# Two-layer encoder: half-step feed-forwards around gated grid and banded attention

A Trainium2 kernel in Tile, and a series of changes to it. Each change is traced through the code, then its result is given.

Each of two layers runs a feed-forward, a mixing block with two attention branches (`sw` and `na`) and a second feed-forward, with the fp32 operands of its matrix products split into two float32r parts. PE runs in code order under `manual_schedule`, and the code order is made by a virtual clock: matmul groups call `tick`, and `defer` queues transposes, attention fronts and output steps in `later` by time. In `mix`, `ORDER` interleaves projections with fronts; a front computes scores and the softmax, `turn` transposes the probabilities `P_LAG` ticks later, and `back` multiplies by the values `V_LAG` ticks after that. ScalarE and VectorE evacuate PSUM and split operands, GpSimd shares the softmax with them and builds the `na` biases, and the scheduler inserts their semaphores. Slots of the tags `S`, `qk`, `sc`, `g` and others are handed on when the last access of the earlier tile is done.

## The inputs

The reference program's inputs, by name, type and shape:

~~~text
x: float32 [1, 256, 1024]
ffn1_norm: float32 [2, 1024]
ffn1_w_gate: float32 [2, 1024, 2816]
ffn1_w_up: float32 [2, 1024, 2816]
ffn1_w_down: float32 [2, 2816, 1024]
mix_norm: float32 [2, 1024]
w_in: float32 [2, 1024, 4352]
b_gate: float32 [2, 2048]
na_q_norm: float32 [2, 64]
na_k_norm: float32 [2, 64]
na_rpb: float32 [2, 8, 15, 31]
sw_q_norm: float32 [2, 64]
sw_k_norm: float32 [2, 64]
sw_sink: float32 [2, 8]
t5_rel_table: float32 [32, 8]
w_branch_na: float32 [2, 512, 1024]
w_branch_sw: float32 [2, 512, 1024]
w_out: float32 [2, 1024, 1024]
ffn2_norm: float32 [2, 1024]
ffn2_w_gate: float32 [2, 1024, 2816]
ffn2_w_up: float32 [2, 1024, 2816]
ffn2_w_down: float32 [2, 2816, 1024]
~~~

## The kernel

This version passes the check below.

~~~python
import math
from contextlib import ExitStack
import numpy as np
import concourse.bass as bass
import concourse.tile as tile
from concourse import mybir
from concourse.masks import make_identity
from concourse._compat import with_exitstack
F32 = mybir.dt.float32
F32R = mybir.dt.float32r
I32 = mybir.dt.int32
BF16 = mybir.dt.bfloat16
AF = mybir.ActivationFunctionType
ALU = mybir.AluOpType
AX = mybir.AxisListType
PSUM = bass.MemoryType.PSUM
DRAM = bass.MemoryType.DRAM
P = 128
D = 1024
S = 256
L = 2
FF = 2816
T = S // P
KD = D // P
FC = 256
NFC = FF // FC
NH = 8
DH = 64
GW = 64
ROWS = S // GW
NRC = 31
NRR = 15
HB = NRR * NRC
T2W = 5 * NRC + GW
EPS = 1e-6
NEG = -1e30
RING = 6
RAW = 4
LAG = 3
H_LAG, NORM_LAG, QK_LAG, P_LAG, V_LAG, M_LAG = 7.4, 4, 22.5, 10, 7.5, 8
ORDER = ("Q0 Q1 K0 K1 q1 q0 k0 a5 k1 a0 a4 v0 a0 a5 v1 a2 g0 a4 a0 g1 a0 a4 g2 a0 g3 a0 a6 g4 a5 g5 a1 "
         "g6 a0 g7")
FMIN = -3.0e38
IN_W = 4352
@with_exitstack
def hybrid_encoder(ctx, tc, x, gains, w_gu1, w_d1, w_in, b_gate, qk_gain, rpb, sink, t5,
                   w_bna, w_bsw, w_out, w_gu2, w_d2, c_mask, c_hot, c_band, out):
    nc = tc.nc
    const = ctx.enter_context(tc.tile_pool(name="const", bufs=1))
    ring = ctx.enter_context(tc.tile_pool(name="ring", bufs=1))
    act = ctx.enter_context(tc.tile_pool(name="act", bufs=1))
    small = ctx.enter_context(tc.tile_pool(name="small", bufs=4))
    ps_g = ctx.enter_context(tc.tile_pool(name="ps_g", bufs=2, space=PSUM))
    ps_acc = ctx.enter_context(tc.tile_pool(name="ps_acc", bufs=1, space=PSUM))
    ps_tp = ctx.enter_context(tc.tile_pool(name="ps_tp", bufs=2, space=PSUM))
    dram = ctx.enter_context(tc.tile_pool(name="dram", bufs=1, space=DRAM))
    gain = const.tile([P, 3 * L, KD], F32, name="gain")
    nc.scalar.dma_start(gain, gains)
    xs = []
    for t in range(T):
        xt = act.tile([P, D], F32, name=f"x{t}", tag=f"x{t}")
        for h in range(2):
            nc.sync.dma_start(xt[:, h * 512:(h + 1) * 512], x[t * P:(t + 1) * P, h * 512:(h + 1) * 512])
        xs.append(xt)
    ident = const.tile([P, P], F32, name="ident")
    make_identity(nc, ident)
    ident_r = const.tile([P, P], F32R, name="ident_r")
    nc.vector.tensor_copy(ident_r, ident)
    warm = const.tile([P, 1], F32, name="warm")
    nc.scalar.activation(warm, ident[:, :1], AF.Silu)
    qkg = const.tile([P, L, 4], F32, name="qkg")
    nc.gpsimd.dma_start(qkg, qk_gain)
    for g in (0, 2):
        nc.vector.scalar_tensor_tensor(qkg[:, :, g + 1], qkg[:, :, g + 1], 1.0 / math.sqrt(DH), qkg[:, :, g],
                                       op0=ALU.mult, op1=ALU.mult)
    mask = const.tile([P, GW], F32, name="mask")
    nc.gpsimd.dma_start(mask, c_mask)
    snk = const.tile([P, L * NH], F32, name="snk")
    nc.gpsimd.dma_start(snk, bass.AP(tensor=sink.tensor, offset=sink.offset, ap=[[0, P], [1, L * NH]]))
    def load(src, nk, n, tag="raw"):
        raw = ring.tile([P, 2, 512], F32, name="raw", tag="raw", bufs=RAW)
        wh = ring.tile([P, 2, 512], F32R, name="wh", tag="wh", bufs=RING)
        wl = ring.tile([P, 2, 512], F32R, name="wl", tag="wl", bufs=RING)
        r, h, lo = (w[:, :nk, :n] for w in (raw, wh, wl))
        nc.sync.dma_start(r, src)
        nc.scalar.activation(h, r, AF.Copy)
        nc.vector.tensor_tensor(lo, r, h.bitcast(F32), ALU.subtract)
        return wh, wl
    def columns(w, l, c0, n, nk=KD):
        return [load(w[l, 2 * i * P:(2 * i + 2) * P, c0:c0 + n].rearrange("(k p) n -> p k n", p=P), 2, n)
                for i in range(nk // 2)]
    def rows(w, l, k):
        return load(w[l, k * P:(k + 1) * P, :].rearrange("p (h n) -> p h n", h=2), 2, 512)
    now = [0.0]
    later = []
    def defer(lag, key, fn):
        later.append((now[0] + lag, len(later), key, fn))
        later.sort(key=lambda e: e[0])
    def need(*keys):
        for e in [e for e in later if e[2] in keys]:
            later.remove(e)
            e[3]()
    def tick(cost):
        now[0] += cost
        while later and later[0][0] <= now[0]:
            later.pop(0)[3]()
    def three(ps, xh, xl, wh, wl, first, last):
        nc.tensor.matmul(ps, xh, wh, start=first, stop=False)
        nc.tensor.matmul(ps, xh, wl, start=False, stop=False)
        nc.tensor.matmul(ps, xl, wh, start=False, stop=last)
    def rsqrt(v, n):
        y = small.tile([P, 24], F32, name="rs_y", tag="rs_y")[:, :n]
        a = small.tile([P, 24], F32, name="rs_a", tag="rs_a")[:, :n]
        nc.vector.tensor_scalar(y.bitcast(I32), v.bitcast(I32), -0.5, float(0x5F3759DF),
                                op0=ALU.mult, op1=ALU.add)
        if n == 1:
            for _ in range(3):
                nc.gpsimd.tensor_tensor(a, y, y, ALU.mult)
                nc.gpsimd.tensor_tensor(a, a, v, ALU.mult)
                nc.gpsimd.tensor_scalar(a, a, -0.5, 1.5, op0=ALU.mult, op1=ALU.add)
                last = nc.gpsimd.tensor_tensor(y, y, a, ALU.mult)
            rstd_done[0] = last
            return y
        for _ in range(3):
            nc.vector.scalar_tensor_tensor(a, y, -0.5, y, op0=ALU.mult, op1=ALU.mult)
            nc.vector.tensor_tensor(a, a, v, ALU.mult)
            nc.vector.scalar_tensor_tensor(y, a, 1.5, y, op0=ALU.add, op1=ALU.mult)
        return y
    def flipped(ap):
        step, n = ap.ap[-1]
        return bass.AP(tensor=ap.tensor, offset=ap.offset + step * (n - 1), ap=[*ap.ap[:-1], [-step, n]])
    def split_to(hi, lo, src):
        nc.scalar.activation(hi, src, AF.Copy)
        nc.vector.tensor_tensor(lo, src, hi.bitcast(F32), ALU.subtract)
    rstd_done = [None]
    xT = [None] * T
    rstd = [None] * T
    def norm(t, n):
        xh = act.tile([P, KD, P], F32R, name=f"xh{t}", tag=f"xh{t}")
        xl = act.tile([P, KD, P], F32R, name=f"xl{t}", tag=f"xl{t}")
        for half in range(2):
            tp = ps_tp.tile([P, 4, P], F32, name="tp", tag="tp")
            for i in range(4):
                k = 4 * half + i
                nc.tensor.transpose(tp[:, i, :], xs[t][:, k * P:(k + 1) * P], ident)
            xg = act.tile([P, 4, P], F32, name="xg", tag="xg", bufs=2)
            nc.vector.tensor_tensor(
                xg, tp, gain[:, n, 4 * half:4 * half + 4].unsqueeze(2).to_broadcast([P, 4, P]), ALU.mult)
            split_to(xh[:, 4 * half:4 * half + 4, :], xl[:, 4 * half:4 * half + 4, :], xg)
        xT[t] = (xh, xl)
        junk = act.tile([P, D], BF16, name="junk", tag="xg", bufs=2)
        ssq = small.tile([P, 1], F32, name="ssq", tag="ssq")
        nc.scalar.activation(junk, xs[t], AF.Square, accum_out=ssq)
        v = small.tile([P, 1], F32, name="ms", tag="ms")
        nc.vector.tensor_scalar(v, ssq, 1.0 / D, EPS, op0=ALU.mult, op1=ALU.add)
        rstd[t] = rsqrt(v, 1)
    def project(t, pieces, n):
        need(("norm", t))
        ps = ps_g.tile([P, 512], F32, name="g", tag="g")
        xh, xl = xT[t]
        for k in range(KD):
            wh, wl = pieces[k // 2]
            three(ps[:, :n], xh[:, k, :], xl[:, k, :], wh[:, k % 2, :n], wl[:, k % 2, :n], k == 0, k == KD - 1)
            tick(n / 512)
        return ps
    ACC = ((("pt", 1), ("po", 1)), (("sc", 2), ("sc", 2)))
    def out_rows(get, nk, w, l, groups, scale, after):
        acc = [[ps_acc.tile([P, 512], F32, name="acc", tag=tag, bufs=n) for tag, n in pair] for pair in ACC]
        k0 = 0
        for g in (*[1] * (nk - sum(groups)), *groups):
            pieces = [(k, *rows(w, l, k)) for k in range(k0, k0 + g)]
            k0 += g
            for t in range(T):
                for k, wh, wl in pieces:
                    xh, xl = get(t, k)
                    for d in range(2):
                        three(acc[t][d], xh, xl, wh[:, d, :], wl[:, d, :], k == 0, k == nk - 1)
                        tick(1)
                if k0 == nk:
                    for d in range(2):
                        xd = xs[t][:, d * 512:(d + 1) * 512]
                        nc.vector.scalar_tensor_tensor(xd, acc[t][d], scale, xd, op0=ALU.mult, op1=ALU.add)
                    after(t)
    def ffn(l, n, w_gu, w_d, after):
        with tc.tile_pool(name="ffn", bufs=1) as fp:
            hs = {}
            tps = {}
            def turn(c, t, hh):
                if t == 0:
                    tps[c] = ps_tp.tile([P, 2, 2, P], F32, name="tp", tag="tp")
                tp = tps[c]
                for i in range(2):
                    nc.tensor.transpose(tp[:, i, t, :], hh[:, i * P:(i + 1) * P], ident)
                if t == T - 1:
                    hi = fp.tile([P, 2, 2, P], F32R, name="hi", tag="hi", bufs=NFC)
                    lo = fp.tile([P, 2, 2, P], F32R, name="lo", tag="lo", bufs=NFC)
                    split_to(hi, lo, tp)
                    hs[c] = (hi, lo)
            for c in range(NFC):
                pieces = columns(w_gu, l, c * 512, 512)
                for t in range(T):
                    ps = project(t, pieces, 512)
                    sg = fp.tile([P, FC], F32, name="sg", tag="sg", bufs=2)
                    nc.scalar.activation(sg, ps[:, :FC], AF.Silu, scale=rstd[t])
                    hh = fp.tile([P, FC], F32, name="hh", tag="hh", bufs=2)
                    nc.vector.scalar_tensor_tensor(hh, ps[:, FC:], rstd[t], sg, op0=ALU.mult, op1=ALU.mult)
                    defer(H_LAG, ("h", c), lambda c=c, t=t, hh=hh: turn(c, t, hh))
            def get(t, k):
                need(("h", k // 2))
                return [h[:, k % 2, t, :] for h in hs[k // 2]]
            out_rows(get, FF // P, w_d, l, (4,), 0.5, after)
    vec_d = dram.tile([NH, 511], F32, name="vec_d")
    def relative():
        hot = act.tile([P, 512], F32, name="hot", tag="xg", bufs=2)[:32, :511]
        nc.gpsimd.dma_start(hot, c_hot)
        vec = act.tile([P, 512], F32, name="vec", tag="xg", bufs=2)[:NH, :511]
        nc.gpsimd.dma_start(vec, c_band)
        table = small.tile([32, NH], F32, name="table", tag="table", bufs=1)
        nc.gpsimd.dma_start(table, t5)
        ps = ps_acc.tile([P, 512], F32, name="t5", tag="po")[:NH, :511]
        nc.tensor.matmul(ps, table, hot, start=True, stop=True)
        nc.vector.tensor_tensor(vec, ps, vec, ALU.add)
        nc.gpsimd.dma_start(vec_d, vec)
    def mix(l, n, after):
        with tc.tile_pool(name="mix", bufs=1) as mp:
            def normed(ps, t, nh, dst):
                w = nh * DH
                z = mp.tile([P, 512], F32, name="z", tag="z", bufs=2)[:, :w]
                nc.scalar.activation(z, ps[:, :w], AF.Copy, scale=rstd[t])
                sq = act.tile([P, 512], F32, name="sq", tag="xg", bufs=2)[:, :w]
                nc.scalar.activation(sq, z, AF.Square)
                v = small.tile([P, 8], F32, name="hv", tag="hv")[:, :nh]
                nc.vector.tensor_reduce(v, sq.rearrange("p (h d) -> p h d", h=nh), AX.X, ALU.add)
                nc.vector.tensor_scalar(v, v, 1.0 / DH, EPS, op0=ALU.mult, op1=ALU.add)
                r = rsqrt(v, nh)
                nc.vector.tensor_tensor(dst, z.rearrange("p (h d) -> p h d", h=nh),
                                        r.unsqueeze(2).to_broadcast([P, nh, DH]), ALU.mult)
            def queries(key, ps, t, qT):
                qn = act.tile([P, NH, DH], F32, name="qn", tag="xg", bufs=2)
                normed(ps, t, NH, qn)
                qs = mp.tile([P, NH, 2, DH], F32R, name="qs", tag="qk", bufs=2)
                split_to(qs[:, :, 0, :], qs[:, :, 1, :], qn)
                def turn():
                    for half in range(2):
                        tp = ps_tp.tile([P, 4, P], F32R, name="tp", tag="tp")
                        for j in range(4):
                            nc.tensor.transpose(tp[:, j, :], qs[:, 4 * half + j].rearrange("p two d -> p (two d)"),
                                                ident_r)
                        nc.scalar.activation(qT[:, 4 * half:4 * half + 4, t * P:(t + 1) * P], flipped(tp), AF.Copy)
                defer(QK_LAG, key, turn)
            def keys(key, ps, t, nh, g, kh, kl):
                kn = mp.tile([P, NH, 2, DH], F32, name="kn", tag="qk", bufs=2)
                normed(ps, t, nh, kn[:, :nh, 0, :])
                nc.gpsimd.tensor_copy(kn[:, :nh, 1, :], kn[:, :nh, 0, :])
                gk = qkg[:, l, g:g + 1]
                def turn():
                    for h0 in range(0, nh, 4):
                        m = min(4, nh - h0)
                        tp = ps_tp.tile([P, 4, P], F32, name="tp", tag="tp")
                        for j in range(m):
                            nc.tensor.transpose(tp[:, j, :], kn[:, h0 + j].rearrange("p two d -> p (two d)"), ident)
                        hi = kh[:, h0:h0 + m, t * P:(t + 1) * P]
                        nc.scalar.activation(hi, tp[:, :m, :], AF.Copy, scale=gk)
                        nc.vector.scalar_tensor_tensor(kl[:, h0:h0 + m, t * P:(t + 1) * P], tp[:, :m, :], gk,
                                                       hi.bitcast(F32), op0=ALU.mult, op1=ALU.subtract)
                defer(QK_LAG, key, turn)
            def values(hi, lo, ps, t):
                nc.scalar.activation(hi, ps, AF.Copy, scale=rstd[t])
                nc.vector.scalar_tensor_tensor(lo, ps, rstd[t], hi.bitcast(F32), op0=ALU.mult, op1=ALU.subtract)
            def attend(name, ins, qT, kh, kl, kidx, bias_of, vcol, ready, oT, sink_l=None):
                oh, ol = oT
                po = [None, None]
                with tc.issue_after(rstd_done[0].ins):
                    bias = [bias_of(0), bias_of(1)]
                def front(h):
                    need(*ins)
                    if h + 2 < NH:
                        bias.append(bias_of(h + 2))
                    b = bias.pop(0)
                    ps = ps_acc.tile([P, T, S], F32, name="sc", tag="sc", bufs=2)
                    S_ = mp.tile([P, T, S], F32, name="S", tag="S", bufs=LAG)
                    mx = small.tile([P, T], F32, name="mx", tag="mx")
                    sm = small.tile([P, T], F32, name="sm", tag="sm")
                    for t in range(T):
                        for i, k in enumerate((kh, kl)):
                            nc.tensor.matmul(ps[:, t, :], qT[:, h, t * P:(t + 1) * P], k[:, kidx(h), :],
                                             start=i == 0, stop=i == 1)
                    for t in range(T):
                        nc.vector.tensor_tensor_reduce(S_[:, t, :], ps[:, t, :], b(t), 1.0, FMIN,
                                                       ALU.add, ALU.max, mx[:, t:t + 1])
                    if sink_l is None:
                        nc.vector.tensor_scalar(mx, mx, -1.0, None, op0=ALU.mult)
                    else:
                        sk = snk[:, sink_l * NH + h:sink_l * NH + h + 1]
                        nc.vector.tensor_scalar(mx, mx, sk, -1.0, op0=ALU.max, op1=ALU.mult)
                    for t in range(T):
                        nc.scalar.activation(S_[:, t, :], S_[:, t, :], AF.Exp, bias=mx[:, t:t + 1],
                                             accum_out=sm[:, t:t + 1])
                    if sink_l is not None:
                        es = small.tile([P, T], F32, name="es", tag="es")
                        nc.scalar.activation(es, mx, AF.Exp, bias=sk)
                        nc.vector.tensor_tensor(sm, sm, es, ALU.add)
                    nc.vector.reciprocal(sm, sm)
                    nc.gpsimd.tensor_tensor(S_, S_, sm.unsqueeze(2).to_broadcast([P, T, S]), ALU.mult)
                    defer(P_LAG, (name, h, 0), lambda: turn(h, S_))
                def turn(h, S_):
                    tp = ps_acc.tile([P, T, T, P], F32, name="pt", tag="pt")
                    for t in range(T):
                        for kt in range(T):
                            nc.tensor.transpose(tp[:, kt, t, :], S_[:, t, kt * P:(kt + 1) * P], ident)
                    ph = mp.tile([P, T, T, P], F32R, name="ph", tag="ph", bufs=2)
                    pl = mp.tile([P, T, T, P], F32R, name="pl", tag="pl", bufs=2)
                    split_to(ph, pl, tp)
                    defer(V_LAG, (name, h, 1), lambda: back(h, ph, pl))
                def back(h, ph, pl):
                    assert ready()
                    if h % 2 == 0:
                        po[0] = ps_acc.tile([P, 2, T, P], F32, name="po", tag="po")
                        po[1] = mp.tile([P, T, P], F32, name="o", tag="o", bufs=2)
                    for kt in range(T):
                        for i, p in enumerate((ph, pl)):
                            nc.tensor.matmul(po[0][:, h % 2], vcol(kt, h), p[:, kt], start=kt + i == 0,
                                             stop=kt + i == 2)
                    a, b = (0, DH) if h % 2 == 0 else (DH, 0)
                    o, ov = po[1], flipped(po[0][:, h % 2])
                    nc.scalar.activation(o[a:a + DH], ov[b:b + DH], AF.Copy)
                    nc.vector.tensor_tensor(o[a:a + DH], o[a:a + DH], ov[a:a + DH], ALU.add)
                    if h % 2:
                        split_to(oh[:, h // 2], ol[:, h // 2], o)
                for h in range(NH):
                    yield lambda h=h: front(h)
            def pair(name, tag, shape):
                both = mp.tile([P, 2, *shape], F32R, name=name, tag=tag)
                return both[:, 0], both[:, 1]
            sqT = mp.tile([P, NH, S], F32R, name="sqT", tag="sq")
            skT = pair("skT", "sk", [2, S])
            sv = mp.tile([P, T, 2, 3 * DH], F32R, name="sv")
            qT = mp.tile([P, NH, S], F32R, name="qT")
            kT = (mp.tile([P, NH, S], F32R, name="kh", tag="kh"), mp.tile([P, NH, S], F32R, name="kl"))
            va = mp.tile([P, T, NH, P], F32R, name="va")
            oB = pair("oB", "oB", [4, T, P])
            oA = pair("oA", "sq", [4, T, P])
            gate = [mp.tile([P, T, 2, 512], F32, name=f"gate{br}") for br in range(2)]
            chunk = {}
            def unit(c0, n, t):
                if c0 not in chunk:
                    chunk[c0] = columns(w_in, l, c0, n)
                return project(t, chunk[c0], n)
            def sw_kv(t):
                ps = unit(2048, 256, t)
                keys(f"K{t}", ps, t, 2, 3, *skT)
                v = ps[:, P:2 * P].rearrange("p (h d) -> p h d", h=2)
                values(sv[:, t, :, :DH], sv[:, t, :, DH:2 * DH], v, t)
                nc.gpsimd.tensor_copy(sv[:, t, :, 2 * DH:], sv[:, t, :, :DH])
            def na_v(t):
                v = unit(1024, 512, t).rearrange("p (j e d) -> p j e d", j=4, e=2)
                w = va[:, t].rearrange("p (j e) (c d) -> p j e c d", e=2, c=2)
                for e in range(2):
                    values(w[:, :, e, e, :], w[:, :, e, 1 - e, :], v[:, :, e, :], t)
            def gates(t, c):
                bb = mp.tile([P, 512], F32, name="bb", tag="bb")
                nc.sync.dma_start(bb, bass.AP(tensor=b_gate.tensor, offset=b_gate.offset + (l * 4 + c) * 512,
                                              ap=[[0, P], [1, 512]]))
                g = gate[c // 2][:, t, c % 2, :]
                nc.vector.scalar_tensor_tensor(g, unit(2304 + c * 512, 512, t), rstd[t], bb, op0=ALU.mult, op1=ALU.add)
                nc.scalar.activation(g, g, AF.Tanh, scale=0.5)
            def sw_bias(h):
                b = mp.tile([P, 384], F32, name="t5b", tag="t5b", bufs=2)
                nc.gpsimd.dma_start(b, bass.AP(tensor=vec_d.tensor, offset=vec_d.offset + h * 511, ap=[[1, P], [1, 384]]))
                return lambda t: b[:, P - t * P:P - t * P + S]
            def na_bias(h):
                t2 = mp.tile([P, T2W], F32, name="t2", tag="t2", bufs=2)
                for r in range(2):
                    nc.gpsimd.dma_start(
                        t2[r * GW:(r + 1) * GW],
                        bass.AP(tensor=rpb.tensor,
                                offset=rpb.offset + (l * NH + h) * HB + (4 + r) * NRC + 15 - (GW - 1),
                                ap=[[1, GW], [1, T2W]]))
                b = mp.tile([P, T, ROWS, GW], F32, name="b", tag="b", bufs=3)
                base = t2[:, :]
                src = bass.AP(tensor=base.tensor, offset=base.offset + 2 * NRC,
                              ap=[base.ap[0], [-2 * NRC, T], [NRC, ROWS], [1, GW]])
                nc.gpsimd.tensor_tensor(b, src, mask[:, None, None, :].to_broadcast([P, T, ROWS, GW]), ALU.add)
                return lambda t: b[:, t].rearrange("p r c -> p (r c)")
            sw = attend("sw", ("Q0", "Q1", "K0", "K1"), sqT, *skT, lambda h: h // 4, sw_bias,
                        lambda kt, h: sv[:, kt, h // 4, h % 2 * DH:h % 2 * DH + P], lambda: True, oB, sink_l=l)
            na = attend("na", ("q0", "q1", "k0", "k1"), qT, *kT, lambda h: h, na_bias,
                        lambda kt, h: va[:, kt, h, :], lambda: "v1" in done, oA)
            step = {
                "Q": lambda t: queries(f"Q{t}", unit(1536, 512, t), t, sqT),
                "K": sw_kv,
                "q": lambda t: queries(f"q{t}", unit(0, 512, t), t, qT),
                "k": lambda t: keys(f"k{t}", unit(512, 512, t), t, NH, 1, *kT),
                "v": na_v,
                "g": lambda i: gates(i % 2, i // 2),
            }
            done = set()
            heads = iter([*[(sw, h) for h in range(NH)], *[(na, h) for h in range(NH)]])
            due = 0
            for token in ORDER.split():
                if token[0] == "a":
                    it, h = next(heads)
                    due = max(due, now[0] + int(token[1:]))
                    defer(due - now[0], ("front", it is na, h), next(it))
                else:
                    step[token[0]](int(token[1:]))
                    done.add(token)
            need(*[("front", True, h) for h in range(NH)])
            def branch(br, acc, t, pieces, ks):
                oh, ol = (oA, oB)[br]
                for k in ks:
                    wh, wl = pieces[k // 2]
                    for stage in range(2):
                        need((("na", "sw")[br], 2 * k, stage), (("na", "sw")[br], 2 * k + 1, stage))
                    three(acc, oh[:, k, t, :], ol[:, k, t, :], wh[:, k % 2, :], wl[:, k % 2, :], k == 0, k == 3)
                    tick(1)
            def gated(br, acc, t, d):
                g = gate[br][:, t, d, :]
                nc.vector.scalar_tensor_tensor(g, g, 1.0, acc, op0=ALU.add, op1=ALU.mult)
            def local(d):
                pieces = columns(w_bsw, l, d * 512, 512, 4)
                for t in range(T):
                    acc = ps_g.tile([P, 512], F32, name="g", tag="g")
                    branch(1, acc, t, pieces, range(4))
                    gated(1, acc, t, d)
            mT = [[act.tile([P, KD, P], F32R, name=f"x{p}{t}", tag=f"x{p}{t}") for p in "hl"] for t in range(T)]
            def merge(t, d):
                tp = ps_tp.tile([P, 4, P], F32, name="tp", tag="tp")
                for j in range(4):
                    nc.tensor.transpose(tp[:, j, :], gate[0][:, t, d, j * P:(j + 1) * P], ident)
                split_to(*(m[:, 4 * d:4 * d + 4, :] for m in mT[t]), tp)
            def grid(d):
                pieces = columns(w_bna, l, d * 512, 512, 4)
                acc = [ps_acc.tile([P, 512], F32, name="br", tag="sc", bufs=2) for _ in range(T)]
                for ks in ((0, 1, 2), (3,)):
                    for t in range(T):
                        branch(0, acc[t], t, pieces, ks)
                for t in range(T):
                    gated(0, acc[t], t, d)
                    g = gate[0][:, t, d, :]
                    nc.vector.tensor_tensor(g, g, gate[1][:, t, d, :], ALU.add)
                    defer(M_LAG, ("merge", t, d), lambda t=t: merge(t, d))
            for d in range(2):
                local(d)
                grid(d)
            def get(t, k):
                need(("merge", t, k // 4))
                return [m[:, k, :] for m in mT[t]]
            out_rows(get, KD, w_out, l, (4, 4), 0.5, after)
    def store(t):
        nc.sync.dma_start(out[t * P:(t + 1) * P, :], xs[t])
    def soon(n):
        return lambda t: defer(NORM_LAG, ("norm", t), lambda: norm(t, n))
    for t in range(T):
        norm(t, 0)
    defer(40, "relative", relative)
    for l in range(L):
        ffn(l, 3 * l, w_gu1, w_d1, soon(3 * l + 1))
        mix(l, 3 * l + 1, soon(3 * l + 2))
        ffn(l, 3 * l + 2, w_gu2, w_d2, soon(3 * l + 3) if l + 1 < L else store)
def _t5_constants():
    rel = np.arange(-255, 256)
    nb, exact = 16, 8
    n = np.abs(rel)
    large = exact + (np.log(np.maximum(n, 1) / exact) / np.log(128 / exact) * (nb - exact)).astype(np.int32)
    bucket = (rel > 0) * nb + np.where(n < exact, n, np.minimum(large, nb - 1))
    hot = (bucket[None, :] == np.arange(32)[:, None]).astype(np.float32)
    band = np.where(n <= 128, 0.0, NEG).astype(np.float32)
    return hot, np.ascontiguousarray(np.broadcast_to(band, (NH, 511)))
def _window_constant():
    q = np.arange(GW)[:, None]
    k = np.arange(GW)[None, :]
    start = np.clip(q - 8, 0, GW - 16)
    m = np.where((k >= start) & (k < start + 16), 0.0, NEG).astype(np.float32)
    return np.ascontiguousarray(np.concatenate([m, m], 0)[::-1])
def kernel(**inputs):
    import concourse.bacc as _bacc
    from concourse.bass_utils import run_bass_kernel_spmd as _run
    a = {k: np.ascontiguousarray(v) for k, v in inputs.items()}
    def gate_up(g, u):
        return np.ascontiguousarray(
            np.stack([g.reshape(L, D, NFC, FC), u.reshape(L, D, NFC, FC)], axis=3)).reshape(L, D, 2 * FF)
    norms = np.stack([a["ffn1_norm"], a["mix_norm"], a["ffn2_norm"]], axis=1).reshape(3 * L, KD, P)
    qk = np.stack([a["na_q_norm"], a["na_k_norm"], a["sw_q_norm"], a["sw_k_norm"]], axis=2)
    hot, band = _t5_constants()
    arrays = {
        "x": a["x"].reshape(S, D),
        "gains": np.ascontiguousarray(norms.transpose(2, 0, 1)),
        "w_gu1": gate_up(a["ffn1_w_gate"], a["ffn1_w_up"]),
        "w_d1": a["ffn1_w_down"],
        "w_in": a["w_in"],
        "b_gate": a["b_gate"],
        "qk_gain": np.ascontiguousarray(np.concatenate([qk, qk], axis=1).transpose(1, 0, 2)),
        "rpb": a["na_rpb"],
        "sink": a["sw_sink"],
        "t5": a["t5_rel_table"],
        "w_bna": a["w_branch_na"],
        "w_bsw": a["w_branch_sw"],
        "w_out": a["w_out"],
        "w_gu2": gate_up(a["ffn2_w_gate"], a["ffn2_w_up"]),
        "w_d2": a["ffn2_w_down"],
        "c_mask": _window_constant(),
        "c_hot": hot,
        "c_band": band,
    }
    nc = _bacc.Bacc("TRN2", target_bir_lowering=False, num_devices=1)
    feeds, args = {}, []
    for name, v in arrays.items():
        feeds[f"in_{name}"] = v
        args.append(nc.dram_tensor(f"in_{name}", v.shape, mybir.dt.from_np(v.dtype), kind="ExternalInput").ap())
    args.append(nc.dram_tensor("out_0", (S, D), F32, kind="ExternalOutput").ap())
    with tile.TileContext(nc, schedule_with_timeline_sim=True) as tc:
        with tc.manual_schedule(engines={mybir.EngineType.PE}):
            hybrid_encoder(tc, *args)
    r = _run(nc, [feeds], core_ids=[0])
    return r.results[0]["out_0"].reshape(1, S, D)
~~~

## The check

Each version is built for the chip and then run in the instruction-level simulator with its race detector on. The run must end, and the outputs must be finite and agree with the reference within bounds. A version can fail by a data race (a PSUM bank conflict among them), a semaphore race, a deadlock, NaN or inf, wrong values, a read of memory that it has not written, or a refusal by the build. The simulator fills memory that was never written with NaN and refuses most reads of bytes that still belong to an earlier tile. Tile gives a tile its slot at its first write; tiles of one tag take their slots in the order in which the code first writes them, while other ready work may be reordered; a deadlock over slots is found when the kernel is built.

## Change 1, to the kernel above

~~~diff
--- before.py
+++ after.py
@@ -37,9 +37,9 @@
 RING = 6
 RAW = 4
 LAG = 3
-H_LAG, NORM_LAG, QK_LAG, P_LAG, V_LAG, M_LAG = 7.4, 4, 22.5, 10, 7.5, 8
-ORDER = ("Q0 Q1 K0 K1 q1 q0 k0 a5 k1 a0 a4 v0 a0 a5 v1 a2 g0 a4 a0 g1 a0 a4 g2 a0 g3 a0 a6 g4 a5 g5 a1 "
-         "g6 a0 g7")
+H_LAG, NORM_LAG, QK_LAG, P_LAG, V_LAG, M_LAG = 6, 4, 18, 10, 5, 5
+ORDER = ("Q0 Q1 K0 K1 q0 q1 k0 a4 k1 a0 a4 v0 a0 a4 v1 a0 a4 g0 a0 g1 a0 a4 g2 a0 g3 a0 a4 g4 a0 g5 "
+         "a0 g6 a0 g7")
 FMIN = -3.0e38
 IN_W = 4352
 @with_exitstack
@@ -396,12 +396,10 @@
             }
             done = set()
             heads = iter([*[(sw, h) for h in range(NH)], *[(na, h) for h in range(NH)]])
-            due = 0
             for token in ORDER.split():
                 if token[0] == "a":
                     it, h = next(heads)
-                    due = max(due, now[0] + int(token[1:]))
-                    defer(due - now[0], ("front", it is na, h), next(it))
+                    defer(int(token[1:]), ("front", it is na, h), next(it))
                 else:
                     step[token[0]](int(token[1:]))
                     done.add(token)
~~~

The change shortens four lags, reorders the projection and `a` tokens in `ORDER`, and defers each front by its own token's number without the running maximum `due`. Two things are to be checked: whether the fronts of each generator run in head order, so that `bias.pop(0)` returns the bias of head `h`, and whether the `qk` and `S` slots come free without PE waiting on its own later transposes.

Count ticks from the start of `mix`: a 512-column projection costs 8, `K0` and `K1` cost 4 each. Tokens defer by 0 or 4, less than the 8 of the next step, and `a0` stands before `a4` in each pair. The requested times therefore only rise, from 52 to 128, and both generators run heads 0 to 7. Each front up to head 5 appends `bias_of(h + 2)` behind the two made at the start, and every front pops the first, which is head `h`'s.

A `qk` tile takes the slot of the second projection before it. The turns reach PE at 26, 34, 38, 42, 50, 58, 66 and 74. A projection feels a late `qk` write through two `g` banks and two `z` slots, so it needs no turn later than that of the sixth before it: `k0` at 40 after 26, `v1` at 64 after 42.

A front takes the `S` slot of the third before it. The tightest pairs are `sw` 4 at 68 after a turn at 67 and `sw` 6 at 76 after 75; the others have three ticks or more. Every wait points to earlier PE work.

Verdict: it passes the check.

Result: the version passed the check.

## Change 2, to the kernel above

~~~diff
--- before.py
+++ after.py
@@ -37,9 +37,9 @@
 RING = 6
 RAW = 4
 LAG = 3
-H_LAG, NORM_LAG, QK_LAG, P_LAG, V_LAG, M_LAG = 7.4, 4, 22.5, 10, 7.5, 8
-ORDER = ("Q0 Q1 K0 K1 q1 q0 k0 a5 k1 a0 a4 v0 a0 a5 v1 a2 g0 a4 a0 g1 a0 a4 g2 a0 g3 a0 a6 g4 a5 g5 a1 "
-         "g6 a0 g7")
+H_LAG, NORM_LAG, QK_LAG, P_LAG, V_LAG, M_LAG = 3, 4, 10, 10, 5, 3
+ORDER = ("Q0 Q1 K0 K1 q0 q1 a2 k0 a2 k1 a0 a4 v0 a0 a4 v1 a0 a4 g0 a2 g1 a0 a4 g2 a2 g3 a0 a4 g4 a2 g5 "
+         "a0 g6 g7")
 FMIN = -3.0e38
 IN_W = 4352
 @with_exitstack
@@ -285,7 +285,6 @@
                         for i, k in enumerate((kh, kl)):
                             nc.tensor.matmul(ps[:, t, :], qT[:, h, t * P:(t + 1) * P], k[:, kidx(h), :],
                                              start=i == 0, stop=i == 1)
-                    for t in range(T):
                         nc.vector.tensor_tensor_reduce(S_[:, t, :], ps[:, t, :], b(t), 1.0, FMIN,
                                                        ALU.add, ALU.max, mx[:, t:t + 1])
                     if sink_l is None:
~~~

The change shortens four lags, rewrites `ORDER`, and merges the score matmuls and `tensor_tensor_reduce` into one loop over `t`. Two things are to be checked: whether each `S` slot's earlier `turn` comes on PE before the second score matmuls of the front that takes the slot, and whether every `na` call of `back` comes after `v1` has entered `done`.

The merged loop puts the `t=0` reduction before the `t=1` matmuls. Both use one 2048-byte `sc` bank, so PE waits at `t=1` for that reduction, and the reduction waits for an `S` slot. In ticks from the start of `mix`, the fronts run at 42, 50, 57, 60, 65, 68, 73, 76, 82, 89, 92, 98, 105, 108, 114 and 121.

Each turn follows its front by `P_LAG` 10, and a front takes the slot of the third before it. `sw` 3 at 60 follows a turn at 52, and `sw` 4 at 65 follows one at 60. The tightest are `sw` 5 at 68 after 67 and `sw` 7 at 76 after 75; `na` 0 has 82 after 78 and `na` 7 has 121 after 115. The transposes that free each slot are thus already ahead on PE.

`done.add(token)` enters `v1` at tick 72. The first `na` front is at 82, its turn at 92, and with `V_LAG` 5 its `back` at 97. Later `na` heads come after it, so `assert ready()` holds at every call.

Verdict: it passes the check.

Result: the version passed the check.

## Change 3, on top of change 2

~~~diff
--- before.py
+++ after.py
@@ -285,6 +285,7 @@
                         for i, k in enumerate((kh, kl)):
                             nc.tensor.matmul(ps[:, t, :], qT[:, h, t * P:(t + 1) * P], k[:, kidx(h), :],
                                              start=i == 0, stop=i == 1)
+                    for t in range(T):
                         nc.vector.tensor_tensor_reduce(S_[:, t, :], ps[:, t, :], b(t), 1.0, FMIN,
                                                        ALU.add, ALU.max, mx[:, t:t + 1])
                     if sink_l is None:
@@ -312,7 +313,8 @@
                     split_to(ph, pl, tp)
                     defer(V_LAG, (name, h, 1), lambda: back(h, ph, pl))
                 def back(h, ph, pl):
-                    assert ready()
+                    if not ready():
+                        return defer(1, (name, h, 1), lambda: back(h, ph, pl))
                     if h % 2 == 0:
                         po[0] = ps_acc.tile([P, 2, T, P], F32, name="po", tag="po")
                         po[1] = mp.tile([P, T, P], F32, name="o", tag="o", bufs=2)
@@ -395,12 +397,10 @@
             }
             done = set()
             heads = iter([*[(sw, h) for h in range(NH)], *[(na, h) for h in range(NH)]])
-            due = 0
             for token in ORDER.split():
                 if token[0] == "a":
                     it, h = next(heads)
-                    due = max(due, now[0] + int(token[1:]))
-                    defer(due - now[0], ("front", it is na, h), next(it))
+                    defer(int(token[1:]), ("front", it is na, h), next(it))
                 else:
                     step[token[0]](int(token[1:]))
                     done.add(token)
~~~

The change splits the score loop in two again, replaces the assertion in `back` by a deferral of one unit, and drops the running maximum `due`. Two things are to be checked: whether each generator's fronts still run in head order, so that `bias.pop(0)` matches head `h`, and whether every even head's `back` precedes its odd partner's, so that both use the same `po` pair.

Without `due`, each front is deferred by its token's own number, 0, 2 or 4. The next step lasts 8 ticks, and within each pair `a0` stands before `a4`. The requests, in ticks from the start of `mix`, are 42, 50, 56, 60, 64, 68, 72, 76 for `sw` and 82, 88, 92, 98, 104, 108, 114, 120 for `na`. They rise throughout, so heads run 0 to 7. The list starts with biases 0 and 1, front `h` appends `h + 2` while that is below 8, and `bias.pop(0)` returns bias `h`.

`P_LAG` 10 and `V_LAG` 5 are the same for all heads, which preserves that order. The `sw` calls of `back` fall at 57, 65, 72, 75, 80, 83, 88, 91 and the `na` calls at 97, 104, 107, 113, 120, 123, 129, 136. `v1` enters `done` at 72, and `ready` of `sw` is always true, so the deferral is never taken.

Each even call makes `po[0]` and `po[1]`, and the next call of that generator is its odd partner. With the loops split, all four score matmuls are issued before the first reduction.

Verdict: it passes the check.

Result: the version passed the check.

## Change 4, on top of change 3

~~~diff
--- before.py
+++ after.py
@@ -285,7 +285,6 @@
                         for i, k in enumerate((kh, kl)):
                             nc.tensor.matmul(ps[:, t, :], qT[:, h, t * P:(t + 1) * P], k[:, kidx(h), :],
                                              start=i == 0, stop=i == 1)
-                    for t in range(T):
                         nc.vector.tensor_tensor_reduce(S_[:, t, :], ps[:, t, :], b(t), 1.0, FMIN,
                                                        ALU.add, ALU.max, mx[:, t:t + 1])
                     if sink_l is None:
@@ -313,8 +312,7 @@
                     split_to(ph, pl, tp)
                     defer(V_LAG, (name, h, 1), lambda: back(h, ph, pl))
                 def back(h, ph, pl):
-                    if not ready():
-                        return defer(1, (name, h, 1), lambda: back(h, ph, pl))
+                    assert ready()
                     if h % 2 == 0:
                         po[0] = ps_acc.tile([P, 2, T, P], F32, name="po", tag="po")
                         po[1] = mp.tile([P, T, P], F32, name="o", tag="o", bufs=2)
~~~

The change merges the score matmuls and `tensor_tensor_reduce` into one loop over `t` and restores `assert ready()` in `back`. Two things are to be checked: whether `v1` is in `done` at every `na` call of `back`, and whether the `turn` that frees an `S` slot precedes on PE the second score matmuls of the front that takes that slot.

`step["v"](1)` ends at tick 72 from the start of `mix`, and `done.add(token)` enters `v1` there. The first `na` token is the `a2` after `g0`, at 80, so its front runs at 82, its turn at 92 and its `back` at 97. The following `na` calls of `back` fall at 104, 107, 113, 120, 123, 129 and 136. All find `v1`, and `ready` of `sw` is constantly true, so the assertion holds.

The merged loop makes the `t=1` matmuls wait for the `t=0` reduction, since both use one 2048-byte `sc` bank. That reduction first writes `S_` and needs one of 3 slots, freed by the transposes of the third front before. Fronts run at 42, 50, 57, 60, 65, 68, 73, 76, then 82, 89, 92, 98, 105, 108, 114, 121, and turns come 10 ticks after each.

The closest cases are `sw` 5 at 68 against a turn at 67 and `sw` 7 at 76 against 75. Every other front has at least three ticks. The freeing transposes precede on PE, so no `S` slot makes PE wait for work behind itself.

Verdict: it passes the check.

Result: the version passed the check.

## Change 5, on top of change 3

~~~diff
--- before.py
+++ after.py
@@ -285,7 +285,6 @@
                         for i, k in enumerate((kh, kl)):
                             nc.tensor.matmul(ps[:, t, :], qT[:, h, t * P:(t + 1) * P], k[:, kidx(h), :],
                                              start=i == 0, stop=i == 1)
-                    for t in range(T):
                         nc.vector.tensor_tensor_reduce(S_[:, t, :], ps[:, t, :], b(t), 1.0, FMIN,
                                                        ALU.add, ALU.max, mx[:, t:t + 1])
                     if sink_l is None:
~~~

The change merges two loops in `front`, so each `t` has its score matmuls followed at once by its `tensor_tensor_reduce`. Two things are to be checked: whether the `turn` that frees each `S` slot stands on PE ahead of the `t=1` matmuls of the front reusing it, and whether the `start` matmul for `t=1` preserves the `t=0` scores in the `sc` bank until they are read.

The `t=0` reduction, now ahead of the `t=1` matmuls, first writes `S_` and takes one of `LAG = 3` slots. The slot comes from the third front before, through the transposes of its `turn`, 10 ticks after that front. In ticks from the start of `mix`, the turns of the first thirteen fronts fall at 52, 60, 67, 70, 75, 78, 83, 86, 92, 99, 102, 108 and 115. The fronts that take those slots run at 60, 65, 68, 73, 76, 82, 89, 92, 98, 105, 108, 114 and 121. Each turn is earlier, by one tick at least, and PE keeps code order, so the `t=1` matmuls wait only for work that depends on PE instructions ahead of them.

`ps` holds 2 × 256 F32 values, one 2048-byte bank, and the `t=0` group ends with `stop` before `t=1` starts. The Trainium skill's page "PSUM — Partial Sum Buffer" states that a starting matmul clears the bank's written-bits and leaves bytes it does not write. The `t=1` matmuls write other columns and, sharing the bank, wait for the `t=0` reader, so its scores are read intact.

Verdict: it passes the check.

Result: the version passed the check.

## Change 6, to the kernel above

~~~diff
--- before.py
+++ after.py
@@ -313,7 +313,8 @@
                     split_to(ph, pl, tp)
                     defer(V_LAG, (name, h, 1), lambda: back(h, ph, pl))
                 def back(h, ph, pl):
-                    assert ready()
+                    if not ready():
+                        return defer(1, (name, h, 1), lambda: back(h, ph, pl))
                     if h % 2 == 0:
                         po[0] = ps_acc.tile([P, 2, T, P], F32, name="po", tag="po")
                         po[1] = mp.tile([P, T, P], F32, name="o", tag="o", bufs=2)
@@ -400,8 +401,7 @@
             for token in ORDER.split():
                 if token[0] == "a":
                     it, h = next(heads)
-                    due = max(due, now[0] + int(token[1:]))
-                    defer(due - now[0], ("front", it is na, h), next(it))
+                    defer(int(token[1:]), ("front", it is na, h), next(it))
                 else:
                     step[token[0]](int(token[1:]))
                     done.add(token)
~~~

The change defers each front by its own token's number without the running maximum `due`, and makes `back` defer itself by one unit when `ready()` is false. Two things are to be checked: whether every odd head's `back` follows its even partner's and uses that pair's `po`, and whether fronts of one generator run in head order, so that `bias.pop(0)` returns the bias of head `h`.

`ORDER` has `a4 a0` after `g0`, at tick 80 from the start of `mix`. Head 6 of `sw` is deferred to 84 and head 7 to 80. `later` is sorted by time, so head 7's front runs at 81, before head 6's at 84. Their turns follow at 91 and 94, their `back` calls are due at 98.5 and 101.5. `ready` is true for `sw`, so nothing is put off. Head 7 finds the `po` pair of heads 4 and 5. Its `o` still holds head 4 in partitions 0 to 63 and receives head 7 above them, and `split_to` writes this to index 3 of `oB`. Head 6 then fills a new `o`, which only a following odd head would split; none follows, and head 6 is lost.

After head 5's front the bias list holds biases 6 and 7, and neither head 6 nor 7 appends, since `h + 2 < NH` fails. Head 7 pops bias 6, and head 6 pops bias 7. This fault comes first in time, the misplaced outputs second. Both pass through `oB` and `w_bsw` into the output.

Verdict: it gives wrong values.

Result: the version gave wrong values.

~~~text
output 0 (1, 256, 1024): relative error 7.767e-01 (under 2e-2 is asked for); farthest at (0, 112, 727): 20.94667625427246 for 3.6330065727233887
~~~
